# A change to a kernel

A Trainium2 kernel in raw Bass. Each change is traced through the code before it is run; then its result is given, and at the end why.

## The inputs

From the reference program:

~~~python
D_MODEL = 1024
BATCH = 1
SEQ = 512
DEPTH = 2
CHUNK = 64
N_META = 16
N_A_LAYERS = DEPTH // 2
N_B_LAYERS = DEPTH - N_A_LAYERS
CONV_W = 3
HEAD_DIM = 64
N_HEADS = D_MODEL // (2 * HEAD_DIM)
ROT_DIM = HEAD_DIM // 4
ROPE_THETA = 500000.0
Q_BLOCK = 128
N_GROUPS = 4
EXPERTS_PER_GROUP = 8
N_EXPERTS = N_GROUPS * EXPERTS_PER_GROUP
TOP_K = 2
D_EXPERT = 512
ROW_BLOCK = 128
EPS = 1e-6
kernel_name = "yoco_shortconv_diffattn_hiermoe"
_drawn_inputs = setup_inputs
def setup_inputs(seed: int = 0) -> dict:
    key = jax.random.key(seed)
    ks = jax.random.split(key, 24)
    d, f, e = D_MODEL, D_EXPERT, N_EXPERTS
    nrm = lambda k, shp, s: jax.random.normal(k, shp, jnp.float32) * s
    gain = lambda k, shp: 1.0 + 0.02 * jax.random.normal(k, shp, jnp.float32)
    return {
        "x": jax.random.normal(ks[0], (BATCH, SEQ, d), jnp.float32),
        "meta_tokens": nrm(ks[1], (N_META, d), 1.0),
        "a_norm": gain(ks[2], (N_A_LAYERS, d)),
        "a_w_in": nrm(ks[3], (N_A_LAYERS, d, 3 * d), d ** -0.5),
        "a_conv": nrm(ks[4], (N_A_LAYERS, CONV_W, d), CONV_W ** -0.5),
        "a_w_out": nrm(ks[5], (N_A_LAYERS, d, d), d ** -0.5),
        "kv_norm": gain(ks[6], (d,)),
        "w_kv": nrm(ks[7], (d, 2 * d), d ** -0.5),
        "b_norm": gain(ks[8], (N_B_LAYERS, d)),
        "b_w_q": nrm(ks[9], (N_B_LAYERS, d, d), d ** -0.5),
        "b_lambda": nrm(ks[10], (N_B_LAYERS, 4, HEAD_DIM), 0.1),
        "b_subln": gain(ks[11], (N_B_LAYERS, 2 * HEAD_DIM)),
        "b_w_out": nrm(ks[12], (N_B_LAYERS, d, d), d ** -0.5),
        "ffn_norm": gain(ks[13], (DEPTH, d)),
        "r_group": nrm(ks[14], (DEPTH, d, N_GROUPS), d ** -0.5),
        "r_group_b": nrm(ks[15], (DEPTH, N_GROUPS), 0.01),
        "r_expert": nrm(ks[16], (DEPTH, d, e), d ** -0.5),
        "r_expert_b": nrm(ks[17], (DEPTH, e), 0.01),
        "e_gate": nrm(ks[18], (DEPTH, e, d, f), d ** -0.5),
        "e_up": nrm(ks[19], (DEPTH, e, d, f), d ** -0.5),
        "e_down": nrm(ks[20], (DEPTH, e, f, d), f ** -0.5),
        "final_norm": gain(ks[21], (d,)),
    }
def setup_inputs(seed=0):
    import zlib
    import numpy as np
    out = dict(_drawn_inputs(seed))
    spreads = {}
    factors = {'b_norm': 3.684,
     'b_subln': 4.117,
     'r_group_b': 8.0,
     'r_expert_b': 3.019,
     'final_norm': 2.749}
    for name, (base, spread) in spreads.items():
        noise = np.random.default_rng([zlib.crc32(name.encode()), seed]).standard_normal(out[name].shape)
        drawn = base * np.exp(spread * noise) if base else spread * noise
        out[name] = __import__('jax').numpy.asarray(drawn.astype(out[name].dtype))
    for name, factor in factors.items():
        out[name] = (out[name] * factor).astype(out[name].dtype)
    return out
~~~

## The kernel

This version passes the check below. Parts that the changes do not touch are left out, as marked.

~~~python
import math
from contextlib import ExitStack
import concourse.bass as bass
from concourse import mybir
F32 = mybir.dt.float32
F32R = mybir.dt.float32r
U32 = mybir.dt.uint32
I32 = mybir.dt.int32
ALU = mybir.AluOpType
ACT = mybir.ActivationFunctionType
AX = mybir.AxisListType.X
P = 128
D = 1024
KC = D // P
SEQ, META = 512, 16
NX = SEQ // P
LEN = SEQ + META
HALF = LEN // 2
W = 512
FE = 512
FC = FE // P
G, EPG = 4, 8
E = G * EPG
HD, NH = 64, 8
ROT = HD // 4
EPS = 1e-6
LAM_INIT = 0.8 - 0.6 * math.exp(-0.3)
C = 64
NBLK = -(-LEN // C)
SPREAD = 1024
EMPTY = 4 * SPREAD
DH = D // 2
LOW_AT = 32
MAXMORE = 16
MORE_STEPS = 2 * MAXMORE + 4
RING = 6
LEAD = (0, 3, 6, 9)
EARLY = 5
UNIT = KC * W
U_IN, U_AOUT = 0, 6
U_MOE0 = U_AOUT + 4
U_KVQ = U_MOE0 + 3 * (E - len(LEAD))
U_QT = U_KVQ + 12
U_BOUT = U_QT + 1
U_MOE1 = U_BOUT + 4
U_MOE = (U_MOE0, U_MOE1)
ORDER = ("gate", "up", "down")
assert all((U_MOE[l] + 3 * u) % RING < RING - 1 for l in range(2) for u in range(2))
QUARTERS = 4
S_IN, S_AOUT = 0, 3 * KC
S_KVQ = S_AOUT + 2 * QUARTERS
S_BOUT = S_KVQ + 6 * QUARTERS
T_OUT, T_KVQ, T_BOUT = NX + 1, 2 * (NX + 1), 3 * (NX + 1)
PAIRS = E // 2
CONST = {}
# ... lines 56 to 60 left out
NCONST = _at
def rows(t):
    return P if t < NX else META
def cols(t):
    return (META + t * P, META + (t + 1) * P) if t < NX else (0, META)
class Tally:
    def __init__(self, eng, sem):
        self.eng, self.sem, self.n = eng, sem, 0
    def order(self, ins):
        ins.then_inc(self.sem, 1)
        self.n += 1
        self.eng.wait_ge(self.sem, self.n)
def build(nc, x, meta_tokens, a_norm, a_w_in, a_conv, a_w_out, kv_norm, w_kv, b_norm, b_w_q, b_lambda, b_subln,
          b_w_out, ffn_norm, r_group, r_group_b, r_expert, r_expert_b, e_gate, e_up, e_down, final_norm, table, out):
    with ExitStack() as ctx:
        def sb(name, shape, dt=F32):
            return ctx.enter_context(nc.sbuf_tensor(name, shape, dt))
        def sem(name):
            return ctx.enter_context(nc.semaphore(name))
        hn_dram = [nc.dram_tensor(f"hn_rows{l}", [(LEN, SEQ)[l], D], F32).ap() for l in range(2)]
        y_dram = [nc.dram_tensor(f"expert_rows{l}", [2 * SPREAD, D], F32).ap() for l in range(2)]
        hn_halves = [a.rearrange("r (a n) -> (r a) n", a=2) for a in hn_dram]
        y_halves = [a.rearrange("r (a n) -> (r a) n", a=2) for a in y_dram]
        with ExitStack() as names:
            parts = [names.enter_context(nc.sbuf_tensor(f"parts{i}", [P, n], F32R))
# ... lines 86 to 91 left out
        nat = sb("nat", [P, 2, D])
# ... lines 93 to 99 left out
        rbias = sb("rbias", [P, 2, G + E])
# ... lines 101 to 103 left out
        rstd = sb("rstd", [P, 8])
# ... lines 105 to 115 left out
        actT = act17[:, :].rearrange("p (k n) -> p k n", k=KC)
# ... lines 117 to 122 left out
        logit = act17[:, 0:180].rearrange("p (t n) -> p t n", t=NX + 1)
# ... lines 124 to 127 left out
        before = act17[:, 1024:1216].rearrange("p (c n) -> p c n", n=E)
# ... lines 129 to 136 left out
        V = arena[:, KC * LEN:KC * LEN + 5 * D].rearrange("p (t n) -> p t n", n=D)
# ... lines 138 to 166 left out
        def y_in(t, k):
            if t == NX and k == 1:
                return square[0:META, :]
            return arena[0:rows(t), (2 * t + k) * D:(2 * t + k + 1) * D]
        def cst(name, r=P):
            a, n = CONST[name]
            return const[0:r, a:a + n]
        ident = cst("ident")
        ps = ctx.enter_context(nc.psum_tensor("ps", [P, 8, W], F32))
        flat = ps[:, :, :].rearrange("p b n -> p (b n)")
# ... lines 177 to 184 left out
        dve_step, act_step = sem("dve_step"), sem("act_step")
        params_ready, conv_turned, conv_ready = sem("params_ready"), sem("conv_turned"), sem("conv_ready")
        w_high_ready, w_low_ready = sem("w_high_ready"), sem("w_low_ready")
        act_high_ready, act_low_ready = sem("act_high_ready"), sem("act_low_ready")
        lam_ready, lam_exp = sem("lam_ready"), sem("lam_exp")
        squared = sem("squared")
        scaled = sem("scaled")
        rstd_ready = sem("rstd_ready")
        turned = [sem(f"turned{n}") for n in range(4)]
        turned_out = [sem(f"turned_out{n}") for n in range(4)]
        in_done, c_copied, u_taken, b_taken = sem("in_done"), sem("c_copied"), sem("u_taken"), sem("b_taken")
        out_done = sem("out_done")
        mixed = sem("mixed")
        logits_done = sem("logits_done")
        hn_stored = [[sem(f"hn_stored{l}{b}") for b in range(2)] for l in range(2)]
        shifted, exped = sem("shifted"), sem("exped")
        members, ranked = sem("members"), sem("ranked")
        placed, more_known = sem("placed"), sem("more_known")
        hidden_ready, hidden_turned = sem("hidden_ready"), sem("hidden_turned")
        tabled, rows_ready = sem("tabled"), sem("rows_ready")
        gathered = [[sem(f"gathered{l}{b}") for b in range(2)] for l in range(2)]
# ... lines 206 to 233 left out
        N_PARAM = 17
        def tiles_of(layer):
            return NX + 1 if layer == 0 else NX
        A_OUT_AT = {KC - 3: (0,), KC - 2: (1,), KC - 1: (2, 3)}
        SPLIT_ORDER = [0, 1]
# ... lines 239 to 241 left out
        SPLITS = {i: n + 1 for n, i in enumerate(SPLIT_ORDER)}
        B_OUT_AT = {n: S_BOUT + i for i, n in enumerate((1, 3, 5, 7, 9, 11, 13, 15))}
        JOBS = ([("k", f, t) for f in range(2) for t in range(NX + 1)]
                + [("v", f, t) for f in range(2) for t in range(NX + 1)]
                + [("q", f, t) for f in range(2) for t in range(NX)])
        LATE = NX - 2
        SPLIT_AFTER = {5 * u + q: S_KVQ + (u + 1) * QUARTERS + q for u in range(5) for q in range(QUARTERS)}
        META_JOBS = [p for p, j in enumerate(JOBS) if j[2] == NX]
        ROT_JOBS = [p for p, j in enumerate(JOBS) if j[0] != "v"]
        STEPS = [(i, hh) for i in range(NX) for hh in range(NH)]
        def keys(i):
            return META + P * (i + 1)
        def o_turned_at(i, a):
            return ps[:, 5 if i < LATE else 2 * (i - LATE) + a, :]
        prob_sum = small[:, 40:64].rearrange("p (b n) -> p b n", n=8)[:, 0:3:2, :]
        def score_view(n):
            i = STEPS[n][0]
            if i < NX - 1:
                return ps[:, 2 * (n % 2):2 * (n % 2) + 2, 0:keys(i)]
            return flat[:, 0:4 * W].rearrange("p (c n) -> p c n", c=2)[:, :, 0:keys(i)]
        MADE = {m + 1 for m in range(U_AOUT, U_MOE0, 2)} | {m + 1 for m in range(U_KVQ, U_QT, 2)} | {m + 1 for m in range(U_BOUT, U_MOE1, 2)} | {U_QT}
        def landing(n):
            return 16 * sum(m not in MADE for m in range(n % RING, n + 1, RING))
        def landed(eng, n):
            eng.wait_ge(ring_landed[n % RING], landing(n))
        def weight_piece(i):
            if i < S_AOUT:
                j, s = divmod(i, 3)
                n = U_IN + 3 * (j // 4) + s
                at = lambda ap: chunks(ap)[:, :, (j % 4) * P:(j % 4 + 1) * P]
                return at(ring[:, n % RING, :]), at(ring_parts[n % RING][:, :]), w_high[:, i % 2], n, None
            base, first = (U_AOUT, S_AOUT) if i < S_KVQ else (U_KVQ, S_KVQ) if i < S_BOUT else (U_BOUT, S_BOUT)
            f, q = divmod(i - first, QUARTERS)
            n = base + 2 * f
            a, b = q * UNIT // QUARTERS, (q + 1) * UNIT // QUARTERS
            return ring[:, n % RING, a:b], ring_parts[n % RING][:, a:b], ring_parts[(n + 1) % RING][:, a:b], n, n + 1
        def row_gain(i, k):
            f, q = divmod(i - S_KVQ, QUARTERS)
            return gain[:, 2 if f < 4 else 4, 2 * q + k:2 * q + k + 1]
        def turned_rows(t):
            return flat[:, t % 2 * KC * P:(t % 2 + 1) * KC * P].rearrange("p (k n) -> p k n", k=KC)
        def act_tile(i):
            group, t = divmod(i, NX + 1)
            a, b = cols(t)
            if group == 3:
                a, b = t * P, (t + 1) * P
            src = (actT, actT2, turned_rows(t), actT)[group]
            src = src[:, :, 0:rows(t)] if group == 2 else src[:, :, a:b]
            high = (front_high, front_high, third_part, front_high)[group][:, :, a:b]
            low = (act17_low, third_part, act17_low, act17_low)[group][:, :, a:b]
            if t == NX and group in (1, 2):
                high, low = packed[:, :, 0:META], packed[:, :, LOW_AT:]
            return src, high, low
        def ring_turn(ex):
            return ex - sum(e < ex for e in LEAD)
        def expert_unit(layer, q, u, part, early):
            n = U_MOE[layer] + 3 * ring_turn(2 * (q if early else EARLY) + u) + ORDER.index(part)
            return n % RING, landing(n) + (0 if early else 16 * (q - EARLY))
        def halved(ap):
            return ap.rearrange("p (a q c) -> p q a c", a=2, c=KC // 2)
        def turned_from(k):
            return k // (KC // 2) * DH + k % (KC // 2)
        def ring_uses(layer, q, u, early):
            if early:
                return U_MOE[layer] + 3 * ring_turn(2 * q + u)
            return q * 6 + (U_MOE[layer] + 3 * (u - len(LEAD)))
        def lead_done(layer, ex):
            return 2 * (len(LEAD) * layer + LEAD.index(ex))
        def lead_landing(layer, ex):
            return 32 * ((len(LEAD) + 1) * layer + 1 + LEAD.index(ex) + (ex > 0))
        def bcast(ap, n, at):
            return ap.unsqueeze(at).to_broadcast([*ap.shape[:at], n, *ap.shape[at:]])
        def load_more(eng, layer):
            eng.wait_ge(more_known, layer + 1)
            return eng.value_load(n_more_i[0:1, 0:1], min_val=0, max_val=MAXMORE)
        @block.sync
        def _(sp):
            free_at = {}
            def unit(n, src, **k):
                if n >= RING:
                    sp.wait_ge(unit_used, free_at[n % RING])
                free_at[n % RING] = n + 1
                sp.dma_start(ring[:, n % RING, :].rearrange("p (k n) -> p k n", **k), src).then_inc(ring_landed[n % RING], 16)
            def split_unit(n, src):
                unit(n, src, k=KC)
                free_at[(n + 1) % RING] = n + 2
# ... lines 328 to 330 left out
            for t in range(1, NX):
                sp.dma_start(h[:, t, :], x[0, t * P:(t + 1) * P, :]).then_inc(x_landed[t], 16)
            sp.dma_start(h[0:META, NX, :], meta_tokens).then_inc(x_landed[NX], 16)
            w_in = a_w_in[0].rearrange("(p k) n -> p k n", k=KC)
            for f in range(2):
# ... lines 336 to 340 left out
            for f in range(2):
                split_unit(U_AOUT + 2 * f, w_o[:, :, f * W:(f + 1) * W])
            def expert_load(layer, part, ex, dst, landing, piece=slice(0, UNIT)):
                w = {"gate": e_gate, "up": e_up, "down": e_down}[part][layer, ex].rearrange("o a b -> (o a) b")
                sp.dma_start(dst[:, piece], w.rearrange("(p k) n -> p (k n)", k=FC if part == "down" else KC)[:, piece]).then_inc(landing, 16)
            def experts(layer):
                done = {"gate": 2, "up": 2, "down": 3}
                def load(ex, u, part, wait):
                    n = U_MOE[layer] + 3 * u + ORDER.index(part)
                    sp.wait_ge(unit_used, free_at[n % RING] if wait is None else wait)
                    expert_load(layer, part, bass.ds(ex, 1), ring[:, n % RING, :], ring_landed[n % RING])
                    free_at[n % RING] = U_MOE[layer] + 3 * (E - len(LEAD) - 2 + u) + done[part]
# ... lines 353 to 368 left out
                def pair(q):
                    for u in range(2):
                        for part in ORDER:
                            load(q * 2 + u, u, part, q * 6 + (U_MOE[layer] + 3 * (u - len(LEAD) - 2) + done[part]))
# ... lines 373 to 427 left out
        def _(pool):
            def alone():
                pool.sem_inc(passed, 1)
# ... lines 431 to 434 left out
            for l in range(2):
                a = l * KC * (G + E)
                pool.dma_start(stage[:, a:a + KC * G], r_group[l].rearrange("(p k) n -> p (k n)", k=KC)).then_inc(param_landed, 16)
                pool.dma_start(stage[:, a + KC * G:a + KC * (G + E)], r_expert[l].rearrange("(p k) n -> p (k n)", k=KC)).then_inc(param_landed, 16)
                pool.dma_start(rbias[:, l, 0:G], r_group_b[l].partition_broadcast(P)).then_inc(param_landed, 16)
                pool.dma_start(rbias[:, l, G:], r_expert_b[l].partition_broadcast(P)).then_inc(param_landed, 16)
            pool.dma_start(stage_conv, a_conv[0].rearrange("w (j p) -> (w j) p", p=P)).then_inc(param_landed, 16)
            pool.dma_start(subln[:, :], b_subln[0].rearrange("(p o) -> p o", o=1)).then_inc(param_landed, 16)
# ... lines 443 to 448 left out
            def root_heads(i):
                pool.wait_ge(heads_meaned, i + 1)
                nc.gpsimd.tensor_tensor(small[:, 32:40], small[:, 24:32], cst("minus_half"), ALU.pow).then_inc(heads_rooted, 1)
                pool.wait_ge(heads_rooted, i + 1)
            def moe(layer):
                nt = tiles_of(layer)
                for t in range(nt):
                    pool.wait_ge(scaled, 5 * (1 + layer) + t + 1)
                    pool.dma_start(hn_dram[layer][t * P:t * P + rows(t), :], nat[0:rows(t), t % 2, :]).then_inc(hn_stored[layer][t % 2], 16)
                for b in range(2):
                    pool.wait_ge(hn_stored[layer][b], 16 * ((nt + 1 - b) // 2))
                pool.wait_ge(rows_ready, 2 * (layer + 1))
                def gather(b, column, n):
                    nc.gpsimd.tensor_copy(src_now[:, b:b + 1], src_row[:, bass.ds(column, 1)]).then_inc(index_set[layer], 1)
                    pool.wait_ge(index_set[layer], n + 1)
                    alone()
                    pool.indirect_dma_start(nat[:, b, 0:DH], None, hn_halves[layer], bass.IndirectOffsetOnAxis(src_now[:, b:b + 1], 0),
                                            bounds_check=2 * (LEN, SEQ)[layer] - 1, oob_is_err=False).then_inc(gathered[layer][b], 16)
# ... lines 467 to 518 left out
        def _(act):
            step = Tally(act, act_step)
            def root_mean_square(phase, t):
                r = rows(t)
                step.order(nc.scalar.activation(nat[0:r, t % 2, :], h[0:r, t, :], ACT.Square, scale=1.0 / math.sqrt(D),
                                                accum_out=ssq[0:r, t:t + 1]))
                nc.scalar.activation(ssq[0:r, t:t + 1], ssq[0:r, t:t + 1], ACT.Sqrt, bias=cst("eps", r)).then_inc(squared, 1)
            def norm_tile(phase, t):
                measure_tile(phase, t)
                scale_tile(phase, t)
            def measure_tile(phase, t):
                if t >= 2:
                    if phase != 2:
                        act.wait_ge(turned[phase], t - 1)
                    if phase in (1, 3):
                        act.wait_ge(hn_stored[(phase - 1) // 2][t % 2], 16 * (t // 2))
                root_mean_square(phase, t)
            def scale_tile(phase, t):
                r = rows(t)
                act.wait_ge(rstd_ready, 5 * phase + t + 1)
                nc.scalar.activation(halved(nat[0:r, t % 2, :]), h[0:r, t, :].rearrange("p (q a c) -> p q a c", a=2, c=KC // 2), ACT.Copy,
                                     scale=rstd[0:r, t:t + 1]).then_inc(scaled, 1)
            def weight_high(i):
                src, _, high, n, n_high = weight_piece(i)
# ... lines 543 to 555 left out
            def act_high(i):
                group, t = divmod(i, NX + 1)
                if group == 0:
                    act.wait_ge(turned_out[0], t + 1)
                elif group == 1:
                    act.wait_ge(b_taken, KC)
# ... lines 562 to 566 left out
                if t == NX and group in (1, 2):
                    src, high = bcast(src, 2, 2), packed[:, :, 0:LOW_AT].rearrange("p k (a n) -> p k a n", a=2)
                nc.scalar.copy(high, src).then_inc(act_high_ready, 1)
            act.wait_ge(const_landed, 32)
            for t in range(NX + 1):
# ... lines 572 to 595 left out
            def moe(layer):
                for t in range(tiles_of(layer)):
                    if t + 1 < tiles_of(layer):
                        act_high((T_OUT, T_BOUT)[layer] + t + 1)
                    act.wait_ge(mixed, (NX + 1) * layer + t + 1)
                    norm_tile(1 + 2 * layer, t)
                for k in range(2):
# ... lines 603 to 646 left out
            for p, (kind, f, t) in enumerate(JOBS):
# ... lines 648 to 658 left out
                if p <= NX:
                    act.wait_ge(rstd_ready, 5 * 2 + t + 1)
                nc.scalar.activation(dst, ps[0:r, 4 + p % 4, :], ACT.Copy, scale=rstd[0:r, t:t + 1]).then_inc(proj_copied, 1)
                if p in SPLIT_AFTER:
                    weight_high(SPLIT_AFTER[p])
            def copy_aT(n):
                i = STEPS[n][0]
                act.wait_ge(a_turned, n + 1)
                if n >= 2:
                    act.wait_ge(av_done, n - 1)
                nc.scalar.copy(probT[n % 2][:, 0:(i + 2) * P], flat[:, 4 * W:4 * W + (i + 2) * P]).then_inc(aT_copied, 1)
            def copy_o(i):
                act.wait_ge(av_done, NH * (i + 1))
                if i >= 2:
                    act.wait_ge(o_turned, 2 * (i - 1))
                nc.scalar.copy(nat[:, i % 2, :], flat[:, 6 * W:8 * W]).then_inc(o_copied, 1)
                act.wait_ge(o_copied, i + 1)
                if i == 0:
                    act.wait_ge(rot_turned, len(ROT_JOBS))
                if i >= 1:
                    act.wait_ge(o_ready, i)
                nc.scalar.activation(square, nat[:, i % 2, :], ACT.Square).then_inc(o_squared, 1)
            for n, (i, hh) in enumerate(STEPS):
                if n >= NH and n % NH == 3:
# ... lines 683 to 699 left out
                act.wait_ge(combined[1], t + 1)
                if t >= 2:
                    act.wait_ge(act_step, step.n)
                root_mean_square(4, t)
        @block.tensor
        def _(pe):
            mm = nc.tensor.matmul
            def turn(phase, t):
                r = rows(t)
                pe.wait_ge(scaled, 5 * (phase - (phase == 3)) + t + 1)
                if t >= 1:
                    pe.wait_ge(turned_out[phase], t)
                for k in range(KC):
                    last = nc.tensor.transpose(flat[:, k * P:k * P + r], nat[0:r, t % 2, turned_from(k):(k // (KC // 2) + 1) * DH:KC // 2], ident[0:r, 0:r])
                last.then_inc(turned[phase], 1)
            pe.wait_ge(const_landed, 32)
            for t in range(NX + 1):
                turn(0, t)
            pe.wait_ge(act_low_ready, NX + 1)
            for j in range(KC):
                for s in range(3):
                    g = 3 * j + s
                    if g == 2:
                        pe.wait_ge(param_landed, 16 * N_PARAM)
                        nc.tensor.transpose(ps[:, 7, 0:3 * KC], stage_conv, ident[0:3 * KC, 0:3 * KC]).then_inc(conv_turned, 1)
                    if g == 3:
                        pe.wait_ge(conv_ready, 1)
# ... lines 727 to 738 left out
                    if j % 4 == 3:
                        pe.wait_ge(in_done, g + 1)
                        pe.sem_inc(unit_used, 1)
            def meta_product(bank, n):
                w_low, w_high = (chunks(ring_parts[m % RING][:, :]) for m in (n, n + 1))
                for k in range(KC):
                    if k:
                        mm(ps[0:META, bank, :], packed[:, k, 0:META], w_low[:, k, :], start=False, stop=False)
                    last = mm(ps[0:LOW_AT + META, bank, :], packed[:, k, :], w_high[:, k, :], start=(k == 0), stop=(k == KC - 1))
                    if not k:
                        mm(ps[0:META, bank, :], packed[:, k, 0:META], w_low[:, k, :], start=False, stop=False)
                return last
            def product(bank, high, low, n, first_piece):
                w_low, w_high = (chunks(ring_parts[m % RING][:, :]) for m in (n, n + 1))
                for k in range(KC):
                    if first_piece is not None and k % 2 == 0:
                        pe.wait_ge(w_low_ready, SPLITS[first_piece + k // 2])
                    for i, (x, w) in enumerate(((high, w_high), (high, w_low), (low, w_high))):
                        last = mm(bank, x[:, k, :], w[:, k, :], start=(k == 0 and i == 0), stop=(k == KC - 1 and i == 2))
                return last
            def out_proj(layer, t):
                r, n = rows(t), (U_AOUT, U_BOUT)[layer]
                tile = (T_OUT, T_BOUT)[layer] + t
                pe.wait_ge(act_low_ready, tile + 1)
                if t >= 2:
                    pe.wait_ge(mixed, (NX + 1) * layer + t - 1)
                b = 4 + 2 * (t % 2)
                _, high, low = act_tile(tile)
                for f in range(2):
                    last = meta_product(b + f, n + 2 * f) if t == NX else product(ps[0:r, b + f, :], high, low, n + 2 * f, (S_AOUT, S_BOUT)[layer] + f * QUARTERS if t == 0 else None)
                last.then_inc(out_done, 1)
            def logits(layer, t):
                r = rows(t)
                pe.wait_ge(turned_out[1 + 2 * layer], t + 1)
                a = cols(t)[0]
                for k in range(KC):
                    last = mm(ps[0:r, 2, t * (G + E):(t + 1) * (G + E)], actT[:, k, a:a + r], wr[:, layer, k, :],
                              start=(k == 0), stop=(k == KC - 1))
                last.then_inc(logits_done, 1)
            def gate_up(b, pair_w, halfway=None):
                for k in range(KC):
                    a, c = divmod(k, KC // 2)
                    x = xT[:, b, (2 * c + a) * C:(2 * c + a + 1) * C]
                    for f in range(2):
                        w = pair_w[:, :, k * FE:(k + 1) * FE].rearrange("p g (m q i) -> p g q m i", q=2, i=2)[:, :, f]
                        last = mm(ps[f * C:(f + 1) * C, 2 + b, :].rearrange("p (g m i) -> p g m i", g=2, i=2), x, w, start=(k == 0), stop=(k == KC - 1))
                    if halfway is not None and k == KC // 2 - 1:
                        last.then_inc(halfway, 1)
                return last
            def turn_block(b):
                pe.sem_inc(passed, 1)
                for c in range(KC // 2):
                    last = nc.tensor.transpose(ps[:, b, c * P:(c + 1) * P], nat[:, b, c:DH:KC // 2], ident)
                return last
            def turn_hidden(b):
                pe.sem_inc(passed, 1)
                for c in range(2):
                    last = nc.tensor.transpose(ps[:, 4 + b, c * P:(c + 1) * P], hidden[:, b, c:FE // 2:2], ident)
                return last
            def down(b, w):
                for f in range(FC):
                    a, c = divmod(f, 2)
                    for o in range(2):
                        last = mm(ps[o * C:(o + 1) * C, 6 + b, :], hT[:, b, (2 * c + a) * C:(2 * c + a + 1) * C],
                                  w[:, f * D + o * DH:f * D + (o + 1) * DH], start=(f == 0), stop=(f == FC - 1))
                return last
            def table_rows(column, nt):
                for n in range(2 * nt):
                    for f in range(2):
                        last = mm(ps[f * C:(f + 1) * C, 2, column:column + E], at_slot[:, n, :], row_of[:, n, :],
                                  start=(n == 0), stop=(n == 2 * nt - 1))
                return last
            def moe(layer):
                nt = tiles_of(layer)
                ph = 1 + 2 * layer
                for t in range(nt):
                    if layer == 1 and t == 0:
                        pe.wait_ge(exp_done, 2 * len(STEPS))
                        for a in range(2):
                            turn_o(LATE, a)
                    out_proj(layer, t)
                    if layer == 1 and t == 0:
                        for a in range(2):
                            turn_o(NX - 1, a)
                        pe.wait_ge(o_copied, NX)
                    if layer == 1 and t == 1:
                        pe.wait_ge(oT_copied, 2 * NX)
                    if t == nt - 1:
                        pe.wait_ge(out_done, (NX + 1) * layer + nt)
                        pe.sem_inc(unit_used, 4)
                    if t == 0:
                        pe.wait_ge(params_ready, 4)
                    if t >= 1:
                        turn(ph, t - 1)
                    if t >= 2:
                        logits(layer, t - 2)
                turn(ph, nt - 1)
                logits(layer, nt - 2)
                logits(layer, nt - 1)
                pe.wait_ge(members, layer + 1)
                span = (nt + 1) * E
                mm(ps[:, 3, 0:span], cst("upper"), member[:, 0:nt + 1, :].rearrange("p t e -> p (t e)"), start=True, stop=False)
                mm(ps[:, 3, 0:span], cst("ones"), before[:, 0:nt + 1, :].rearrange("p t e -> p (t e)"), start=False, stop=True
                   ).then_inc(ranked, 1)
                pe.wait_ge(placed, layer + 1)
                table_rows(0, nt).then_inc(tabled, 1)
                def pair(q, early, last_pair):
# ... lines 846 to 899 left out
            def turn_stream(t):
                r = rows(t)
                pe.wait_ge(combined[0], t + 1)
                if t >= 2:
                    pe.wait_ge(act_low_ready, T_KVQ + t - 1)
                for k in range(KC):
                    last = nc.tensor.transpose(turned_rows(t)[:, k, 0:r], h[0:r, t, k:D:KC], ident[0:r, 0:r])
                last.then_inc(turned[2], 1)
            def project(p):
# ... lines 909 to 915 left out
                if p <= NX:
                    pe.wait_ge(act_low_ready, T_KVQ + t + 1)
                _, high, low = act_tile(T_KVQ + t)
                last = meta_product(4 + p % 4, U_KVQ + 2 * u) if t == NX else product(ps[0:r, 4 + p % 4, :], high, low, U_KVQ + 2 * u, S_KVQ + u * QUARTERS if t == 0 else None)
# ... lines 920 to 923 left out
            def turn_rot(n):
                _, f, t = JOBS[ROT_JOBS[n]]
                r = rows(t)
                pe.wait_ge(roped, n + 1)
                if n >= 2:
                    pe.wait_ge(rot_copied, n - 1)
                for c in range(4):
                    last = nc.tensor.transpose(ps[:, 2 + n % 2, c * P:c * P + r], knat[0:r, n % 2, c * P:(c + 1) * P], ident[0:r, 0:r])
                last.then_inc(rot_turned, 1)
# ... lines 933 to 958 left out
            def turn_a(n):
                i = STEPS[n][0]
                pe.wait_ge(a_ready, n + 1)
                if n >= 1:
                    pe.wait_ge(aT_copied, n)
                for j in range(i + 1):
                    nc.tensor.transpose(flat[:, 4 * W + j * P:4 * W + (j + 1) * P], prob[:, n % 3, 0, META + j * P:META + (j + 1) * P], ident)
                nc.tensor.transpose(flat[:, 4 * W + (i + 1) * P:4 * W + (i + 2) * P], prob[:, n % 3, 0, 0:P], ident).then_inc(a_turned, 1)
            def weigh(n):
                i, hh = STEPS[n]
                pe.wait_ge(aT_copied, n + 1)
                if hh == 0 and i >= 1:
                    pe.wait_ge(o_copied, i)
                o = flat[:, 6 * W + hh * P:6 * W + (hh + 1) * P]
                mm(o, probT[n % 2][:, (i + 1) * P:(i + 2) * P], V[:, NX, hh * P:(hh + 1) * P], start=True, stop=False)
                for j in range(i + 1):
                    last = mm(o, probT[n % 2][:, j * P:(j + 1) * P], V[:, j, hh * P:(hh + 1) * P], start=False, stop=(j == i))
                last.then_inc(av_done, 1)
            def turn_o(i, a):
                pe.wait_ge(o_ready, i + 1)
                for k in range(KC // 2):
                    c = a * KC // 2 + k
                    last = nc.tensor.transpose(o_turned_at(i, a)[:, k * P:(k + 1) * P], nat[:, i % 2, c * P:(c + 1) * P], ident)
                last.then_inc(o_turned, 1)
# ... lines 983 to 1007 left out
        def _(dve):
            v = nc.vector
            step = Tally(dve, dve_step)
            order = step.order
            def rstd_tile(phase, t):
                r = rows(t)
                dve.wait_ge(squared, 5 * phase + t + 1)
                v.reciprocal(rstd[0:r, t:t + 1], ssq[0:r, t:t + 1]).then_inc(rstd_ready, 1)
            def gained(dst, t, g):
                r = rows(t)
                return v.tensor_tensor(dst, flat[:, 0:KC * P].rearrange("p (k n) -> p k n", k=KC)[:, :, 0:r],
                                       bcast(gain[:, g, :], r, 2), ALU.mult)
            def weight_low(i):
                src, low, high, _, _ = weight_piece(i)
                dve.wait_ge(w_high_ready, SPLITS[i])
                if S_KVQ <= i < S_BOUT:
                    for k in range(2):
                        part = slice(k * W, (k + 1) * W)
                        last = v.scalar_tensor_tensor(low[:, part], src[:, part], row_gain(i, k), high[:, part], ALU.mult, ALU.subtract)
                else:
                    last = v.tensor_tensor(low, src, high, ALU.subtract)
                last.then_inc(w_low_ready, 1)
            def act_low(i):
                src, high, low = act_tile(i)
                dve.wait_ge(act_high_ready, i + 1)
                return v.tensor_tensor(low, src, high, ALU.subtract).then_inc(act_low_ready, 1)
            dve.wait_ge(const_landed, 32)
            rstd_tile(0, 0)
            for t in range(NX + 1):
                if t < NX:
                    rstd_tile(0, t + 1)
                dve.wait_ge(turned[0], t + 1)
                gained(actT[:, :, cols(t)[0]:cols(t)[1]], t, 0).then_inc(turned_out[0], 1)
                if t >= 1:
                    act_low(t - 1)
# ... lines 1043 to 1081 left out
            def first_max(vals, n, width, top, index, onehot):
                tmp = work[:, 0:n, 0:width]
                iota = bcast(cst("iota")[:, 0:width], n, 1)
                order(v.tensor_reduce(top, vals, AX, ALU.max))
                order(v.tensor_tensor(tmp, vals, bcast(top, width, 2), ALU.is_equal))
                order(v.scalar_tensor_tensor(tmp, tmp, -100.0, bcast(cst("iota100")[:, 0:width], n, 1), ALU.mult, ALU.add))
                order(v.tensor_reduce(index, tmp, AX, ALU.min))
                order(v.tensor_tensor(onehot, iota, bcast(index, width, 2), ALU.is_equal))
            def moe(layer):
                nt = tiles_of(layer)
                ph = 1 + 2 * layer
                def add_tile(t):
                    r, b = rows(t), 4 + 2 * (t % 2)
                    dve.wait_ge(out_done, (NX + 1) * layer + t + 1)
                    if t == NX:
                        order(v.tensor_tensor(h[0:r, t, :], h[0:r, t, :], flat[LOW_AT:LOW_AT + r, b * W:(b + 2) * W], ALU.add))
                    v.tensor_tensor(h[0:r, t, :], h[0:r, t, :], flat[0:r, b * W:(b + 2) * W], ALU.add).then_inc(mixed, 1)
                def take_tile(t):
                    dve.wait_ge(turned[ph], t + 1)
                    gained(actT[:, :, cols(t)[0]:cols(t)[1]], t, ph).then_inc(turned_out[ph], 1)
                for t in range(nt):
                    if t + 1 < nt:
                        act_low((T_OUT, T_BOUT)[layer] + t + 1)
                    add_tile(t)
                    if t >= 1:
                        take_tile(t - 1)
                    rstd_tile(ph, t)
                take_tile(nt - 1)
                dve.wait_ge(logits_done, (NX + 1) * layer + nt)
                lg = ps[:, 2, 0:nt * (G + E)].rearrange("p (t n) -> p t n", t=nt)
                if nt > NX:
                    order(v.memset(logit[:, NX, :], 0.0))
                    v.tensor_tensor(logit[0:META, NX, :], lg[0:META, NX, :], rbias[0:META, layer, :], ALU.add).then_inc(dve_step, 1)
                    step.n += 1
                order(v.tensor_tensor(logit[:, 0:NX, :], lg[:, 0:NX, :], bcast(rbias[:, layer, :], NX, 1), ALU.add))
                L = logit[:, 0:nt, :]
                gtop, gidx, psum_g, e1 = rv[:, 0, 0:nt], rv[:, 1, 0:nt], rv[:, 2, 0:nt], rv[:, 3, 0:nt]
                v0, v1, i0, i1, pg = (rv[:, c, 0:nt] for c in range(4, 9))
                ghot = hot[:, 0, 0:nt, 0:G]
                first_max(L[:, :, 0:G], nt, G, gtop, gidx, ghot)
                ex = cand[:, 0:nt, 0:G]
                v.tensor_tensor(ex, L[:, :, 0:G], bcast(gtop, G, 2), ALU.subtract).then_inc(shifted, 1)
                prod = work[:, 0:nt, :]
                order(v.tensor_tensor(prod.rearrange("p t (g e) -> p t g e", g=G), L[:, :, G:].rearrange("p t (g e) -> p t g e", g=G),
# ... lines 1126 to 1155 left out
                order(v.tensor_reduce(ranks, work[:, 0:2 * nt, :], AX, ALU.add))
                v.tensor_tensor(at_slot[:, 0:2 * nt, :], bcast(cst("slot"), 2 * nt, 1), bcast(ranks, C, 2), ALU.is_equal).then_inc(placed, 1)
                order(v.tensor_copy(counted[:, :], ps[0:1, 3, nt * E:(nt + 1) * E]))
                flags = spread.rearrange("p (b e) -> p b e", e=E)
# ... lines 1160 to 1171 left out
                def row_numbers(table, t3, dst, src, note):
                    add, row, fold = (t3[:, c, :] for c in range(3))
                    note(v.tensor_scalar(add, table, 0.0, float(EMPTY), ALU.is_equal, ALU.mult))
                    note(v.scalar_tensor_tensor(row, table, -1.0, add, ALU.add, ALU.add))
                    note(v.tensor_scalar(fold, row, float(SPREAD), -2.0 * SPREAD, ALU.is_ge, ALU.mult))
                    note(v.tensor_scalar(row, row, 2.0, cst("half"), ALU.mult, ALU.add))
                    return v.tensor_copy(dst, row), v.tensor_tensor(src, row, fold, ALU.add)
# ... lines 1179 to 1181 left out
                def take_x(b):
                    shape = dict(c=KC // 2, a=2)
                    g = block_gain[:, layer, :].rearrange("p (a c) -> p c a", a=2)
                    return v.tensor_tensor(xT[:, b, :].rearrange("p (c a n) -> p c a n", **shape),
                                           ps[:, b, :].rearrange("p (c a n) -> p c a n", **shape), bcast(g, C, 3), ALU.mult)
                def pair(q, last):
                    for u in range(2):
                        dve.wait_ge(silu_ready, E * layer + q * 2 + u + 1)
                        v.tensor_tensor(hidden[:, u, :], silu[:, u, :], ps[:, 2 + u, FE // 2:], ALU.mult).then_inc(hidden_ready, 1)
                        if not (last and u == 1):
                            dve.wait_ge(x_turned, E * layer + q * 2 + u + 2)
                            take_x(1 - u).then_inc(xT_ready, 1)
# ... lines 1194 to 1206 left out
                    def mo(ins):
                        nonlocal n0
                        ins.then_inc(more_order, 1)
                        n0 += 1
                        dve.wait_ge(more_order, n0)
# ... lines 1212 to 1234 left out
            def combine(layer, t):
                r = rows(t)
                dve.wait_ge(y_landed[layer][t], 32)
                order(v.scalar_tensor_tensor(h[0:r, t, :], y_in(t, 0), gate[0:r, 0, t:t + 1], h[0:r, t, :], ALU.mult, ALU.add))
                v.scalar_tensor_tensor(h[0:r, t, :], y_in(t, 1), gate[0:r, 1, t:t + 1], h[0:r, t, :], ALU.mult, ALU.add
                                       ).then_inc(combined[layer], 1)
# ... lines 1241 to 1249 left out
            def rotate(n):
# ... lines 1251 to 1256 left out
                X = knat[0:r, n % 2, :].rearrange("p (g d) -> p g d", d=HD)[:, :, 0:ROT]
                A = rope[0:r, 0:8 * ROT].rearrange("p (g d) -> p g d", g=8)
                B = rope[0:r, 8 * ROT:16 * ROT].rearrange("p (g d) -> p g d", g=8)
# ... lines 1260 to 1266 left out
            def take_rot(n):
                kind, f, t = JOBS[ROT_JOBS[n]]
                r = rows(t)
                dve.wait_ge(rot_turned, n + 1)
                dst, a = (kT, cols(t)[0]) if kind == "k" else (qT, t * P)
                src = ps[:, 2 + n % 2, :].rearrange("p (c n) -> p c n", c=4)[:, :, 0:r]
                v.tensor_copy(dst[:, 4 * f:4 * f + 4, a:a + r], src).then_inc(rot_copied, 1)
            def add_meta(p):
                kind, f, _ = JOBS[p]
                dst = V[0:META, NX, f * W:(f + 1) * W] if kind == "v" else knat[0:META, ROT_JOBS.index(p) % 2, :]
                dve.wait_ge(proj_copied, p + 1)
                v.scalar_tensor_tensor(dst, ps[LOW_AT:LOW_AT + META, 4 + p % 4, :], rstd[0:META, NX:NX + 1], dst,
                                       ALU.mult, ALU.add).then_inc(meta_added, 1)
                dve.wait_ge(meta_added, META_JOBS.index(p) + 1)
# ... lines 1281 to 1294 left out
            def maxima(n):
                i = STEPS[n][0]
                s = score_view(n)
                for c0, c1 in ((0, 2),) if i < NX - 1 else ((0, 1), (1, 2)):
                    dve.wait_ge(scores_done, 2 * n + c1)
                    order(v.memset(s[0:HD, c0:c1, keys(i) - HD:keys(i)], -3.4028235e38))
                    o = 4 + 2 * (n % 2)
                    v.tensor_reduce(small[:, o + c0:o + c1], s[:, c0:c1, :], AX, ALU.max, negate=True).then_inc(max_ready, c1 - c0)
            def difference(n):
                k = keys(STEPS[n][0])
                i, hh = STEPS[n]
                ratio, second = small[:, 12:13], small[:, 48 + n % 3:49 + n % 3]
                dve.wait_ge(exp_done, 2 * n + 2)
                if n:
                    dve.wait_ge(a_ready, n)
                order(v.reciprocal(small[:, 13:14], second))
                order(v.tensor_scalar(ratio, prob_sum[:, i % 2, hh:hh + 1], small[:, 13:14], lam[:, 5:6], ALU.mult, ALU.mult))
                v.scalar_tensor_tensor(prob[:, n % 3, 0, 0:k], prob[:, n % 3, 1, 0:k], ratio, prob[:, n % 3, 0, 0:k],
                                       ALU.mult, ALU.add).then_inc(a_ready, 1)
            def mean_heads(i):
                dve.wait_ge(o_squared, i + 1)
                order(v.tensor_reduce(small[:, 16:24], square.rearrange("p (h d) -> p h d", d=P), AX, ALU.add))
                sums = prob_sum[:, i % 2, :]
                order(v.scalar_tensor_tensor(small[:, 24:32], sums, EPS, sums, ALU.mult, ALU.mult))
                v.scalar_tensor_tensor(small[:, 24:32], small[:, 16:24], 1.0 / P, small[:, 24:32], ALU.mult, ALU.add).then_inc(heads_meaned, 1)
            def norm_heads(i):
                dve.wait_ge(heads_rooted, i + 1)
                o = nat[:, i % 2, :].rearrange("p (h d) -> p h d", d=P)
                v.tensor_tensor(o, o, bcast(small[:, 32:40], P, 2), ALU.mult).then_inc(o_ready, 1)
            def take_o(i, a):
                dve.wait_ge(o_turned, 2 * i + a + 1)
                v.tensor_scalar(actT[:, a * KC // 2:(a + 1) * KC // 2, i * P:(i + 1) * P], o_turned_at(i, a).rearrange("p (k n) -> p k n", k=KC // 2), subln[:, :], None,
                                ALU.mult).then_inc(oT_copied, 1)
# ... lines 1328 to 1358 left out
_INS = ["x", "meta_tokens", "a_norm", "a_w_in", "a_conv", "a_w_out", "kv_norm", "w_kv", "b_norm", "b_w_q", "b_lambda", "b_subln",
# ... lines 1360 to 1363 left out
    def put(name, values):
        a, n = CONST[name]
        t[:, a:a + n] = values
# ... lines 1367 to 1391 left out
def kernel(**inputs):
# ... lines 1393 to 1397 left out
    for name in _INS:
        a = _np.ascontiguousarray(inputs[name])
        arrays[f"in_{name}"] = a
        args.append(nc.dram_tensor(f"in_{name}", a.shape, mybir.dt.from_np(a.dtype), kind="ExternalInput").ap())
    table = constants()
    arrays["in_table"] = table
    args.append(nc.dram_tensor("in_table", table.shape, F32, kind="ExternalInput").ap())
    args.append(nc.dram_tensor("out", (1, SEQ, D), F32, kind="ExternalOutput").ap())
# ... lines 1406 to 1409 left out
~~~

## The check

Each version is built for the chip and then run in the instruction-level simulator with its race detector on. The run must end, and the outputs must be finite and agree with the reference within bounds. A version can fail by a data race, a semaphore race, a deadlock, NaN or inf, wrong values, a read of memory that it has not written, or a refusal by the build. The simulator fills memory that was never written with NaN and refuses most reads of bytes that still belong to an earlier tile.

## Change 1, to the kernel above

~~~diff
--- before.py
+++ after.py
@@ -193,7 +193,7 @@
         turned = [sem(f"turned{n}") for n in range(4)]
         turned_out = [sem(f"turned_out{n}") for n in range(4)]
         in_done, c_copied, u_taken, b_taken = sem("in_done"), sem("c_copied"), sem("u_taken"), sem("b_taken")
-        out_done = sem("out_done")
+        out_done, out_half = sem("out_done"), sem("out_half")
         mixed = sem("mixed")
         logits_done = sem("logits_done")
         hn_stored = [[sem(f"hn_stored{l}{b}") for b in range(2)] for l in range(2)]
@@ -528,7 +528,7 @@
                 scale_tile(phase, t)
             def measure_tile(phase, t):
                 if t >= 2:
-                    if phase != 2:
+                    if phase == 0:
                         act.wait_ge(turned[phase], t - 1)
                     if phase in (1, 3):
                         act.wait_ge(hn_stored[(phase - 1) // 2][t % 2], 16 * (t // 2))
@@ -706,11 +706,15 @@
             mm = nc.tensor.matmul
             def turn(phase, t):
                 r = rows(t)
-                pe.wait_ge(scaled, 5 * (phase - (phase == 3)) + t + 1)
+                if phase == 0:
+                    pe.wait_ge(scaled, t + 1)
+                else:
+                    pe.wait_ge(mixed, (NX + 1) * (phase // 2) + t + 1)
                 if t >= 1:
                     pe.wait_ge(turned_out[phase], t)
                 for k in range(KC):
-                    last = nc.tensor.transpose(flat[:, k * P:k * P + r], nat[0:r, t % 2, turned_from(k):(k // (KC // 2) + 1) * DH:KC // 2], ident[0:r, 0:r])
+                    rows_in = nat[0:r, t % 2, turned_from(k):(k // (KC // 2) + 1) * DH:KC // 2] if phase == 0 else h[0:r, t, k:D:KC]
+                    last = nc.tensor.transpose(flat[:, k * P:k * P + r], rows_in, ident[0:r, 0:r])
                 last.then_inc(turned[phase], 1)
             pe.wait_ge(const_landed, 32)
             for t in range(NX + 1):
@@ -756,17 +760,20 @@
                     for i, (x, w) in enumerate(((high, w_high), (high, w_low), (low, w_high))):
                         last = mm(bank, x[:, k, :], w[:, k, :], start=(k == 0 and i == 0), stop=(k == KC - 1 and i == 2))
                 return last
-            def out_proj(layer, t):
+            def out_proj(layer, t, f):
                 r, n = rows(t), (U_AOUT, U_BOUT)[layer]
                 tile = (T_OUT, T_BOUT)[layer] + t
-                pe.wait_ge(act_low_ready, tile + 1)
-                if t >= 2:
-                    pe.wait_ge(mixed, (NX + 1) * layer + t - 1)
+                if f == 0:
+                    pe.wait_ge(act_low_ready, tile + 1)
+                    if t >= 2:
+                        pe.wait_ge(mixed, (NX + 1) * layer + t - 1)
                 b = 4 + 2 * (t % 2)
                 _, high, low = act_tile(tile)
-                for f in range(2):
-                    last = meta_product(b + f, n + 2 * f) if t == NX else product(ps[0:r, b + f, :], high, low, n + 2 * f, (S_AOUT, S_BOUT)[layer] + f * QUARTERS if t == 0 else None)
-                last.then_inc(out_done, 1)
+                last = meta_product(b + f, n + 2 * f) if t == NX else product(ps[0:r, b + f, :], high, low, n + 2 * f, (S_AOUT, S_BOUT)[layer] + f * QUARTERS if t == 0 else None)
+                if f == 1:
+                    last.then_inc(out_done, 1)
+                elif t == NX:
+                    last.then_inc(out_half, 1)
             def logits(layer, t):
                 r = rows(t)
                 pe.wait_ge(turned_out[1 + 2 * layer], t + 1)
@@ -816,7 +823,10 @@
                         pe.wait_ge(exp_done, 2 * len(STEPS))
                         for a in range(2):
                             turn_o(LATE, a)
-                    out_proj(layer, t)
+                    out_proj(layer, t, 0)
+                    if t >= 1:
+                        turn(ph, t - 1)
+                    out_proj(layer, t, 1)
                     if layer == 1 and t == 0:
                         for a in range(2):
                             turn_o(NX - 1, a)
@@ -829,11 +839,8 @@
                     if t == 0:
                         pe.wait_ge(params_ready, 4)
                     if t >= 1:
-                        turn(ph, t - 1)
-                    if t >= 2:
-                        logits(layer, t - 2)
+                        logits(layer, t - 1)
                 turn(ph, nt - 1)
-                logits(layer, nt - 2)
                 logits(layer, nt - 1)
                 pe.wait_ge(members, layer + 1)
                 span = (nt + 1) * E
@@ -1092,28 +1099,40 @@
                 ph = 1 + 2 * layer
                 def add_tile(t):
                     r, b = rows(t), 4 + 2 * (t % 2)
-                    dve.wait_ge(out_done, (NX + 1) * layer + t + 1)
                     if t == NX:
-                        order(v.tensor_tensor(h[0:r, t, :], h[0:r, t, :], flat[LOW_AT:LOW_AT + r, b * W:(b + 2) * W], ALU.add))
-                    v.tensor_tensor(h[0:r, t, :], h[0:r, t, :], flat[0:r, b * W:(b + 2) * W], ALU.add).then_inc(mixed, 1)
+                        for f in range(2):
+                            dve.wait_ge((out_half, out_done)[f], (1, NX + 1)[f])
+                            for a in (LOW_AT, 0):
+                                part = slice(f * W, (f + 1) * W)
+                                add = v.tensor_tensor(h[0:r, t, part], h[0:r, t, part], ps[a:a + r, b + f, :], ALU.add)
+                                if (f, a) != (1, 0):
+                                    order(add)
+                        add.then_inc(mixed, 1)
+                    else:
+                        dve.wait_ge(out_done, (NX + 1) * layer + t + 1)
+                        v.tensor_tensor(h[0:r, t, :], h[0:r, t, :], flat[0:r, b * W:(b + 2) * W], ALU.add).then_inc(mixed, 1)
                 def take_tile(t):
                     dve.wait_ge(turned[ph], t + 1)
                     gained(actT[:, :, cols(t)[0]:cols(t)[1]], t, ph).then_inc(turned_out[ph], 1)
                 for t in range(nt):
                     if t + 1 < nt:
                         act_low((T_OUT, T_BOUT)[layer] + t + 1)
-                    add_tile(t)
                     if t >= 1:
                         take_tile(t - 1)
-                    rstd_tile(ph, t)
+                        rstd_tile(ph, t - 1)
+                    add_tile(t)
                 take_tile(nt - 1)
+                rstd_tile(ph, nt - 1)
                 dve.wait_ge(logits_done, (NX + 1) * layer + nt)
                 lg = ps[:, 2, 0:nt * (G + E)].rearrange("p (t n) -> p t n", t=nt)
+                dve.wait_ge(rstd_ready, 5 * ph + nt)
                 if nt > NX:
                     order(v.memset(logit[:, NX, :], 0.0))
-                    v.tensor_tensor(logit[0:META, NX, :], lg[0:META, NX, :], rbias[0:META, layer, :], ALU.add).then_inc(dve_step, 1)
+                    v.scalar_tensor_tensor(logit[0:META, NX, :], lg[0:META, NX, :], rstd[0:META, NX:NX + 1], rbias[0:META, layer, :],
+                                           ALU.mult, ALU.add).then_inc(dve_step, 1)
                     step.n += 1
-                order(v.tensor_tensor(logit[:, 0:NX, :], lg[:, 0:NX, :], bcast(rbias[:, layer, :], NX, 1), ALU.add))
+                order(v.tensor_tensor(logit[:, 0:NX, :], lg[:, 0:NX, :], bcast(rstd[:, 0:NX], G + E, 2), ALU.mult))
+                order(v.tensor_tensor(logit[:, 0:NX, :], logit[:, 0:NX, :], bcast(rbias[:, layer, :], NX, 1), ALU.add))
                 L = logit[:, 0:nt, :]
                 gtop, gidx, psum_g, e1 = rv[:, 0, 0:nt], rv[:, 1, 0:nt], rv[:, 2, 0:nt], rv[:, 3, 0:nt]
                 v0, v1, i0, i1, pg = (rv[:, c, 0:nt] for c in range(4, 9))
~~~

### Trace

1. Hunks in order.
   - A new semaphore `out_half` is made.
   - `measure_tile` keeps the `turned` wait for phase 0 only, so ACT writes to `nat[t%2]` lose it in phases 1 and 3.
   - `turn` waits on `mixed` rather than `scaled` in phases 1 and 3, and transposes `h` rather than `nat` into banks 0 and 1.
   - `out_proj` is cut into halves f = 0, 1 (banks 4 to 7). `out_half` is raised only for tile NX.
   - PE `moe` puts `turn(ph, t - 1)` between the halves, and `logits` (bank 2) runs one tile earlier.
   - DVE `add_tile` is split for t == NX. In the DVE loop `rstd_tile` moves from tile t in trip t to tile t-1 in trip t, behind `take_tile(t - 1)`, and `add_tile(t)` moves to the end of the trip.
   - The logits are multiplied by `rstd` afterwards, with a wait on `rstd_ready`.

2. Does the strided view of `h` give the same transposed blocks? `scale_tile` stores h index 8q + 4a + c at nat index 512a + 4q + c. The old slice for k = 4a + c began at 512a + c with step 4, so row q came from h[8q + k]. The new `h[0:r, t, k:D:KC]` reads 8q + k. The blocks match, apart from the missing factor rstd.

3. Is the missing factor restored? `gained` multiplies by a per-column gain, the logits matmul is linear, and the token index is the partition of `lg`. `bcast(rstd[:, 0:NX], G + E, 2)` scales each row by its own rstd before `rbias` is added. The META rows use `rstd[0:META, NX:NX + 1]`. Only one tensor input, `lg`, lies in PSUM. The arithmetic holds, and the experts still gather the scaled rows stored in `hn_dram`.

4. Can ACT overwrite `nat` too early without the `turned` wait? In phases 1 and 3 the transposes no longer read `nat`; the reader is the store to `hn_dram`. For t >= 2 the kept line `act.wait_ge(hn_stored[(phase - 1) // 2][t % 2], 16 * (t // 2))` covers that store. In layer 1, `turn_o` for tiles 2 and 3 reads nat[0] and nat[1]. ACT's first writes there follow `mixed` 6 and 7, which depend on products that PE issues after those transposes. TensorE matmuls complete in program order according to the Trainium skill's TensorE page, so this access is ordered.

5. Does the split meta add wait properly? In layer 0 with t = 4, `out_half` reaches 1 from f = 0, and `out_done` reaches 5 = NX + 1 from f = 1. The first three adds are each passed to `order`, and the fourth raises `mixed`. Each add reads one PSUM operand, from partition 32 or 0, into 16 rows. `out_half` is raised once in the kernel, since layer 1 has only tiles 0 to 3, so the count agrees.

6. Who produces `rstd` for tile t, and when does ACT need it? ACT's printed loop in layer 0 is unchanged: `act_high((T_OUT, T_BOUT)[layer] + t + 1)`, `act.wait_ge(mixed, ...t + 1)`, then `norm_tile(1 + 2 * layer, t)`. `norm_tile` is `measure_tile` followed by `scale_tile`, and `scale_tile` begins with `act.wait_ge(rstd_ready, 5 * phase + t + 1)`. With T_OUT = 5 and t = 0, the sequence is act_high(6), `mixed` >= 1, Square and Sqrt raising `squared` to 6, then a stop at `rstd_ready` >= 6.

7. DVE in layer 0, by hand. Trip 0: `act_low(6)` waits for `act_high_ready` >= 7, which ACT's act_high(6) supplies. There is no take or rstd because t = 0. `add_tile(0)` waits for `out_done` 1 and raises `mixed` to 1. Trip 1: the first instruction is `act_low(7)`, which waits for `act_high_ready` >= 8. Only after it do `take_tile(0)` and `rstd_tile(1, 0)` come; the latter would raise `rstd_ready` from 5 to 6.

8. Who raises `act_high_ready` to 8? That is `act_high(7)`, which ACT issues at the top of its trip t = 1, after `norm_tile(1, 0)` of trip 0. ACT is stopped inside that call on `rstd_ready` >= 6. The cycle is therefore: DVE at act_low(7) needs ACT's act_high(7), which stands behind ACT's wait for rstd of tile 0, which stands behind DVE's act_low(7). In the earlier order, `rstd_tile(ph, t)` closed trip t, ahead of trip t+1's `act_low`, and so freed ACT.

9. Could hidden lines raise either count in advance? Part of `act_high` and some ACT lines before `moe` are left out. The counts are positional: `act_low(i)` waits for i + 1, and the moe loop starts at tile T_OUT + 1, so exactly T_OUT + 1 = 6 high splits precede it. An extra increment would let `act_low` read a split that has not been made. `rstd_ready` is 5 after phase 0, whose five tiles are numbered by `5 * phase + t + 1`. The printed `rstd_tile` raises it once per tile, and the new final wait `5 * ph + nt` agrees with that. The elided lines at the head of `act_high` can only add waits. The printed copy shows no early supply.

10. Does PE break the cycle? PE issues out_proj(0, 0, both halves), then out_proj(0, 1, 0) once `act_low_ready` is 7. It then does `turn(1, 0)` on `mixed` >= 1 and out_proj(0, 1, 1). For t = 1 it then waits in `logits(0, 0)` for `turned_out` >= 1, which DVE's `take_tile(0)` in trip 1 would raise. PE stops there too. It raises neither `act_high_ready` nor `rstd_ready`, so nothing frees the pair.

11. Another place, in layer 1. `turn(3, t - 1)` now stands ahead of out_proj(1, t, 1), and `take_tile(t - 1)` writes actT columns 16 + 128(t-1) to 16 + 128t. Group 3 reads `act17_low` columns 128t to 128t + 127. If `act17_low` shares bytes with `act17`, as the in-place pattern of `ring_parts` suggests, the first 16 columns of tile t could be overwritten before the second half reads them. The allocation lines are left out, so this remains only possible, and it lies beyond the stop in layer 0.

12. Also in layer 1, `turn(3, 0)` comes ahead of `pe.wait_ge(oT_copied, 2 * NX)` and writes banks 0 and 1, which `take_o(2, a)` reads. `turn` waits for `mixed` 6 from DVE. DVE's call order for `take_o` is left out, so this is not settled, and it too would come later.

13. Weighing. The math and the `nat` reuse hold. The cross-wait in layer 0, trip 1, is independent of timing: ACT waits for `rstd_ready` 6, DVE waits for `act_high_ready` 8, and each increment lies behind the other's wait. It is met before either possible layer 1 race. The forecast is that the run will stop in the first MoE layer with ACT, DVE and PE all waiting.

Verdict before the run: it deadlocks (chance of passing: 3 in 100).

### Result

The version deadlocked.

~~~text
DeadlockException: Deadlock detected!
simulate(): machine quiescent with 56 timeline(s) still parked — deadlock:
  core 0 I-1066: parked on SemWait { wait: SyncWait { sync_type: semaphore, id: 132, ant_name: Some("rstd_ready"), wait_mode: sem_ge_imm, wait_value: Some(6), wait_reg: None }, receive_overhead_ns: 8 }
  core 0 I-3289: parked on SemWait { wait: SyncWait { sync_type: semaphore, id: 138, ant_name: Some("turned_out1"), wait_mode: sem_ge_imm, wait_value: Some(1), wait_reg: None }, receive_overhead_ns: 29 }
[cut]
~~~

## Trying a fix

Steps 6 to 8 found the deadlock: the cut message parks one timeline on `rstd_ready` 6, ACT's wait for tile 0, and PE on `turned_out1` 1. DVE's `rstd_tile` must precede the next `act_low`. Steps 11 and 12 name likely layer 1 hazards, also mended.

~~~diff
--- before.py
+++ after.py
@@ -825,5 +825,5 @@
                             turn_o(LATE, a)
                     out_proj(layer, t, 0)
-                    if t >= 1:
+                    if layer == 0 and t >= 1:
                         turn(ph, t - 1)
                     out_proj(layer, t, 1)
@@ -840,4 +840,6 @@
                         pe.wait_ge(params_ready, 4)
                     if t >= 1:
+                        if layer == 1:
+                            turn(ph, t - 1)
                         logits(layer, t - 1)
                 turn(ph, nt - 1)
@@ -1116,9 +1118,10 @@
                     gained(actT[:, :, cols(t)[0]:cols(t)[1]], t, ph).then_inc(turned_out[ph], 1)
                 for t in range(nt):
+                    if t >= 1:
+                        rstd_tile(ph, t - 1)
                     if t + 1 < nt:
                         act_low((T_OUT, T_BOUT)[layer] + t + 1)
                     if t >= 1:
                         take_tile(t - 1)
-                        rstd_tile(ph, t - 1)
                     add_tile(t)
                 take_tile(nt - 1)
~~~

With `rstd_tile(ph, t - 1)` first in trip t, ACT passes `scale_tile` and reaches the `act_high` that `act_low` awaits; `squared` needs only `mixed` t, already raised. In layer 1 the turn again follows both halves and the `oT_copied` wait, so `take_tile` cannot overwrite columns still being read. All semaphore totals stay the same. The remaining risk is a left-out alias or wait that the earlier layer 0 turns or logits disturb; it seems small. Chance of passing: 83 in 100.

The patched version passed the check.

The pass confirms the `rstd_tile` move; the patched version was not run on a chip. It cures the deadlock. Layer 1 gives up the turn between the halves. Those two hunks guess at the left-out allocation and `take_o` order, and no run tested them alone. The forecast's "`squared` needs only `mixed` t, already raised" is false: from tile 2 on, `measure_tile` also waits for `hn_stored`. That wait forms no cycle here. The try also calls the layer 1 hazards likely, where steps 11 and 12 held them only possible.

## Why change 1 failed

Waits that engines run in order must not form a cycle; the rule comes from the code. Before the change, `rstd_tile(ph, t)` closed each DVE trip, ahead of the next `act_low`, and so protected these lines. A chip would hang as well, because the Trainium skill's page on debugging hangs lists an unsatisfiable set of semaphore waits as a cause.

The trace in hindsight. The forecast of a deadlock was right, and steps 6 to 8 and 10 decided it. Step 9's doubt over left-out lines is settled: no early supply freed the pair. Step 11's doubt over `act17_low` and step 12's over `take_o` were never reached in the failing version, since layer 0 stopped first. The patched version puts layer 1's turn back behind both halves and the `oT_copied` wait, so its pass does not show whether either fault was real.

To carry over. When a producer call is moved to a later loop trip, list the waits now ahead of it on its engine, and check that none needs, directly or through another engine, an increment that the consumer issues only after its own wait.
